# A change to a kernel

A Trainium2 kernel in raw Bass. Each change is traced through the code before it is run; then its result is given, and at the end why.

## The inputs

From the reference program:

~~~python
D_MODEL = 1024
BATCH = 1
SEQ = 256
DEPTH = 2
DEC_BATCH = 8
DEC_SEQ = 8
PAST_LEN = 1024
PAGE_SIZE = 128
HEAD_DIM = 64
N_MIX_HEADS = D_MODEL // HEAD_DIM
A_HEADS = 6
B_HEADS = 5
C_HEADS = N_MIX_HEADS - A_HEADS - B_HEADS
C_DK = 64
C_DV = HEAD_DIM
D_MIX = (A_HEADS + B_HEADS) * HEAD_DIM + C_HEADS * C_DV
D_FF = 2816
MOBA_BLOCK = 256
MOBA_TOPK = 3
MOBA_Q_BLOCK = 16
FOX_Q_BLOCK = 128
HGRN_CHUNK = 64
ROPE_THETA = 10000.0
FOX_BIAS_INIT = 2.0
EPS = 1e-6
NEG_BIG = -1e30
IN_SPLIT_SIZES = (A_HEADS * HEAD_DIM,) * 3 + (B_HEADS * HEAD_DIM,) * 3 + (B_HEADS,) + (C_HEADS * C_DK, C_HEADS * C_DK, C_HEADS * C_DV, C_HEADS * C_DV)
D_IN = sum(IN_SPLIT_SIZES)
kernel_name = 'hymba_moba_fox_hgrn2_macaron_step'
~~~

The reference program's inputs, by name, type and shape:

~~~text
x_prompt: float32 [1, 256, 1024]
x_sample: float32 [8, 8, 1024]
cache_moba_k: float32 [2, 80, 128, 6, 64]
cache_moba_v: float32 [2, 80, 128, 6, 64]
cache_fox_k: float32 [2, 80, 128, 5, 64]
cache_fox_v: float32 [2, 80, 128, 5, 64]
cache_fox_logf: float32 [2, 80, 128, 5]
state_hgrn: float32 [2, 8, 5, 64, 64]
page_table: int32 [8, 8]
norm_ffn1_g: float32 [2, 1024]
ffn1_w_gate: float32 [2, 1024, 2816]
ffn1_w_up: float32 [2, 1024, 2816]
ffn1_w_down: float32 [2, 2816, 1024]
norm_mix_g: float32 [2, 1024]
w_in: float32 [2, 1024, 3397]
fox_f_bias: float32 [2, 5]
hgrn_lb_logits: float32 [2, 320]
hgrn_norm_g: float32 [2, 64]
w_out: float32 [2, 1024, 1024]
norm_ffn2_g: float32 [2, 1024]
ffn2_w_gate: float32 [2, 1024, 2816]
ffn2_w_up: float32 [2, 1024, 2816]
ffn2_w_down: float32 [2, 2816, 1024]
norm_final_g: float32 [1024]
~~~

## The kernel

This version passes the check below. Parts that the changes do not touch are left out, as marked.

~~~python
import itertools
from contextlib import ExitStack
import numpy as np
import concourse.bass as bass
from concourse import mybir
F32 = mybir.dt.float32
F32R = mybir.dt.float32r
I32 = mybir.dt.int32
U32 = mybir.dt.uint32
ALU = mybir.AluOpType
ACT = mybir.ActivationFunctionType
AX = mybir.AxisListType
ds = bass.ds
D, SEQ, DEPTH, DB, DS = 1024, 256, 2, 8, 8
PAST, PAGE = 1024, 128
HD, AH, BH, CH = 64, 6, 5, 5
FF = 2816
NS = DB * DS
NT = SEQ + NS
KT_D = D // 128
FT = FF // 128
NPG = PAST // PAGE
NPOOL = DB * NPG * 5 // 4
BLK = 256
NBLK = PAST // BLK
EPS, NEG = 1e-6, -1e30
SCALE = HD ** -0.5
AW, BW = AH * HD, BH * HD
# ... lines 29 to 39 left out
T = {_n: _j for _j, _n in zip((0, 3, 6, 9, 12, 13, 16, 19, 22, 25, 28), ("qa", "qf", "ka", "kf", "ff", "qc", "fc", "gc", "va", "vf", "ic"))}
def _whole(n, *js):
    return [((_col[n] + 128 * j,), (T[n] + j,)) for j in js]
def _shared(low, high, at=256):
# ... lines 44 to 53 left out
Y_FIRST, Y_ROWS = (0, 128, NT - 128), (slice(0, 128), slice(0, 128), slice(128 - NS, 128))
# ... lines 55 to 117 left out
    for e, (g, at) in enumerate(((0, 0), (0, 8), (1, 0), (1, 8), (0, 16))):
# ... lines 119 to 127 left out
BLOCKS = DB * NBLK
def ring_units():
    order = []
    for L in range(DEPTH):
        order += [(L, "keys", 0, u) for u in range(3)]
        for i in range(BLOCKS):
            q, n = divmod(i, NBLK)
            if i + 1 < BLOCKS:
                order += [(L, "keys", i + 1, u) for u in range(3)]
            if q >= 1:
                order += {0: [], 1: [(L, "weights", q - 1, u) for u in range(3)], 2: [(L, "values", q - 1)], 3: [(L, "out", q - 1)]}[n]
            if i == LEVEL0:
                order += [(L, "sample", 0)]
            if i == END0:
# ... lines 142 to 153 stand in the diff
RING = 3
# ... lines 155 to 161 stand in the diff
        bank, act = ring_bank(*name), read_by_act(name)
        done[bank, act] = done.get((bank, act), 0) + 1
        reads[name] = done[bank, act]
        previous[name] = last.get(bank)
        last[bank] = name
    return reads, previous
READS, PREVIOUS = ring_reads()
class Chain:
    def __init__(self, eng, sem):
        self.eng, self.sem, self.base, self.n = eng, sem, 0, 0
# ... lines 172 to 176 left out
    def link(self, ins):
        self.mark(ins)
        self.catch_up()
# ... lines 180 to 185 left out
def trunk(nc, a, outs):
    ctx = ExitStack()
    with ctx:
        def sb(name, shape, dt=F32, into=ctx):
            return into.enter_context(nc.sbuf_tensor(name, shape, dt))
        def sem(name):
            return ctx.enter_context(nc.semaphore(name))
# ... lines 193 to 200 left out
        pages = sb("pages", [1, DB * NPG], I32)
# ... lines 202 to 209 left out
        with ExitStack() as r8:
            key_pages = sb("key_pages", [128, 4, 768], F32, r8)
# ... lines 212 to 228 left out
            hh = sb("hh", [128, FT, NT], F32R, r2)
            hl = sb("hl", [128, FT, NT], F32R, r2)
        P = sb("P", [128, 32 * NT + 64])
        pt = lambda n: P[:, n * NT:(n + 1) * NT]
        late_pages = P[:, 0:LATE * (AW + BW)].rearrange("p (n c) -> p n c", n=LATE)
        ROW_AT = [384 * n for n in (0, 2, 1, 3, 4)]
        p3 = lambda n: P[:, n * NT:(n + 3) * NT].rearrange("p (j t) -> p j t", j=3)
# ... lines 236 to 238 left out
        tokf = sb("tokf", [128, 3, BH])
        with ExitStack() as r6:
            oh = sb("oh", [128, 8, NT], F32R, r6)
            ol = sb("ol", [128, 8, NT], F32R, r6)
# ... lines 243 to 250 stand in the diff
        minus_max = sb("minus_max", [ROWS, DB, NBLK + 1])
        masked_max = sb("masked_max", [ROWS, NBLK + 1])
# ... lines 253 to 256 left out
        page_column = b[0][0:DB * NPG, 0:1 + DEPTH].bitcast(I32)
        past_logf = [b[1 + l][0:DB * NPG, 0:PAGE * BH] for l in range(DEPTH)]
        x_rows = [P[:, n * D:(n + 1) * D] for n in range(3)]
# ... lines 260 to 263 left out
        mixed = P[:, T["va"] * NT:(T["va"] + 8) * NT].rearrange("p (j t) -> p j t", j=8)
# ... lines 265 to 269 left out
        out_rows = idle[0:ROWS, 3640:3896]
        scaled = [tokp[0:ROWS, n // 2, 768 * (n % 2):768 * (n % 2) + 256] for n in range(NBLK)]
# ... lines 272 to 278 stand in the diff
        waited = sem("waited")
        small_in = sem("small_in")
# ... lines 281 to 289 left out
        vector_step, scalar_step = sem("vector_step"), sem("scalar_step")
# ... lines 291 to 309 left out
        rec_sigmoids_ready, rec_qk_ready, rec_logf_ready = (sem(n) for n in ("rec_sigmoids_ready", "rec_qk_ready", "rec_logf_ready"))
# ... lines 311 to 317 stand in the diff
        read_act = [sem(f"read_act{j}") for j in range(RING)]
        read_dve = [sem(f"read_dve{j}") for j in range(RING)]
        was_read = lambda *name: ((read_act if read_by_act(name) else read_dve)[ring_bank(*name)], READS[name])
# ... lines 321 to 323 left out
        keys_turned, block_scores_done, block_max_ready, row_max_ready, weights_ready = (
            sem(n) for n in ("keys_turned", "block_scores_done", "block_max_ready", "row_max_ready", "weights_ready"))
        products_cleared, forget_copied = sem("products_cleared"), sem("forget_copied")
        past_in, new_max_ready, new_weights_ready, factors_ready, weights_scaled = (
            sem(n) for n in ("past_in", "new_max_ready", "new_weights_ready", "factors_ready", "weights_scaled"))
# ... lines 329 to 333 left out
        out_hi_ready, out_lo_ready = sem("out_hi_ready"), sem("out_lo_ready")
# ... lines 335 to 341 stand in the diff
        wg = [a["ffn1_w_gate"], a["ffn2_w_gate"]]
# ... lines 343 to 353 left out
        def _(sp):
# ... lines 355 to 386 left out
            sp.dma_start(pages[:, :], a["page_table"].rearrange("(o b) n -> o (b n)", o=1)).then_inc(page_table_in, 16)
            sp.dma_start(K[:, 128:], a["consts"][:, 128:]).then_inc(tables_in, 16)
            sp.wait_ge(page_table_in, 16)
            for L in range(DEPTH):
# ... lines 391 to 394 left out
                for c in range(WIN_CHUNKS):
                    s = c % 2
                    parts, second = [], None
                    for j in range(min(2, WIN_TILES - 2 * c)):
                        cols, _ = TILES[2 * c + j]
                        w = 128 // len(cols)
                        parts.append((raw[s][:, :, 128 * j:128 * j + w], winv[:, ds(L * 8, 8), cols[0]:cols[0] + w]))
                        if len(cols) == 2:
                            second = raw[s][:, :, 128 * j + 64:128 * j + 128], winv[:, ds(L * 8, 8), cols[1]:cols[1] + 64]
                    fill(s, L * USES + OFF["win"] + c // 2, parts)
                    if second is not None:
# ... lines 406 to 426 stand in the diff
                        pv = outs[op].rearrange("l b (n p) h d -> p (l b n) (h d)", p=128)
                        sv = outs[os].rearrange("l b t h d -> l (b t) (h d)")
                        sp.dma_start(pv[:, ds(L * 2, 2), :], tokp[:, 0:2, g * 384:g * 384 + w]).then_inc(stored, 16)
# ... lines 430 to 443 stand in the diff
                store_tokens(KEY_OUTS, out_keys)
                sp.dma_start(outs["fox_logf_prompt"].rearrange("l b (n p) h -> p (l b n) h", p=128)[:, ds(L * 2, 2), :],
                             tokf[:, 0:2, :]).then_inc(out_keys, 16)
# ... lines 447 to 454 stand in the diff
                        if q == 1 and pg % 4 == 3:
                            sp.wait_ge(rows_copied_dve, L * 8 + 6)
                            sp.wait_ge(rows_copied_act, L * 7 + 6)
# ... lines 458 to 476 stand in the diff
                    fill(s, L * USES + USES, [(raw[s][:, :, :], gu_v(w)[:, ds(nl * 8, 8), 0:256])])
            for n in range(3):
# ... lines 479 to 482 left out
                dst = outs["y_prompt"].rearrange("b (n p) d -> (b n) p d", p=128)[n] if n < 2 else \
                    outs["y_sample"].rearrange("b t d -> (b t) d")
                sp.dma_start(dst, P[r0:r0 + rows, n * 1024:(n + 1) * 1024]).then_inc(f_out, 16)
# ... lines 486 to 492 stand in the diff
        def _(pool):
# ... lines 494 to 503 left out
            pool.wait_ge(past_sums_copied, 1)
# ... lines 505 to 517 stand in the diff
                    pool.dma_start(to[:, AW:AW + BW], vfv[:, ds(page + L * NPOOL, 1), :].rearrange("p a c -> p (a c)")).then_inc(landed, 16)
                def load_values(q, first, count):
                    for pg in range(first, first + count):
                        pool.wait_ge(values_used, (L * DB + q) * NPG + pg + 1)
                        load_page(q, pg, value_pages[:, pg, :], v_in[pg])
                def load_late_values(first, count):
# ... lines 524 to 534 stand in the diff
                pool.memset(a_blocks[:, :, :], 0.0).then_inc(products_cleared, 1)
                for i in range(BLOCKS):
                    q, n = divmod(i, NBLK)
                    if 6 <= i + 3 < BLOCKS:
                        add_past(i + 3)
                    if n >= 2 and 1 <= q < DB - 1:
                        load_values(q, 4 * (n - 2), 4)
                    if n < 2 and q == DB - 2:
# ... lines 543 to 548 stand in the diff
            def hi(s, use, nk=8, w=256, halves=0):
                act.wait_ge(raw_in[s], (use + 1) * 32)
# ... lines 551 to 553 left out
                act.activation(whi[s][:, 0:nk, 0:w], raw[s][:, 0:nk, 0:w], ACT.Copy).then_inc(hi_done[s], 1)
# ... lines 555 to 560 left out
            def split_x(w, dst, k):
# ... lines 562 to 565 left out
                act.activation(dst[:, k, :], xt(k), ACT.Copy, scale=gains[:, w * 8 + k:w * 8 + k + 1]).then_inc(xh_ready, 1)
# ... lines 567 to 619 left out
            for L in range(DEPTH):
# ... lines 621 to 623 left out
                def copy_rows(m):
# ... lines 625 to 627 left out
                    act.activation(tok(tt)[0:r, ROW_AT[g]:ROW_AT[g] + 384], PS[0:r, 7, 0:384], ACT.Copy).then_inc(rows_copied_act, 1)
                of = lambda n: b[n][:, :].rearrange("p (j t) -> p j t", j=3)
                done = lambda n: L * (WIN_TILES + 1) + 4 + PROJECTED[n]
                for c in range(2, WIN_CHUNKS):
                    hi(c % 2, L * USES + OFF["win"] + c // 2, 8, 256 if c < WIN_CHUNKS - 1 else 128,
                       L * sum(n % 2 == c % 2 for n in SHARED_CHUNKS) + sum(n % 2 == c % 2 and n <= c for n in SHARED_CHUNKS) if c in SHARED_CHUNKS else 0)
                    if c == 7:
                        act.wait_ge(win_used, done("qf"))
                        act.activation(p3(T["qf"]), p3(T["qf"]), ACT.Copy, scale=SCALE).then_inc(qf_scaled, 1)
                    if c == 9:
                        act.wait_ge(z_ready, L * 2 + 1)
                        act.activation(tmp[2][0:BH, :], tmp[1][0:BH, :], ACT.Exp, scale=-1.0).then_inc(z_exp, 1)
                        act.wait_ge(z_ready, L * 2 + 2)
                        act.activation(tmp[1][0:BH, :], tmp[2][0:BH, :], ACT.Ln).then_inc(z_exp, 1)
# ... lines 642 to 648 left out
                    if c == 12:
# ... lines 650 to 656 left out
                        act.activation(of(2), p3(T["gc"]), ACT.Sigmoid).then_inc(rec_sigmoids_ready, 1)
# ... lines 658 to 666 left out
                def copy_keys(i, u):
                    bank = ring_bank(L, "keys", i, u)
                    act.wait_ge(keys_turned, (L * BLOCKS + i) * 3 + u + 1)
                    if L * BLOCKS + i >= 2:
                        act.wait_ge(block_scores_done, L * BLOCKS + i - 1)
                    act.activation(keys_t[i % 2][:, 4 * u:4 * u + 4, :], PS[:, bank, :].rearrange("p (j c) -> p j c", j=4), ACT.Copy).then_inc(read_act[bank], 1)
# ... lines 673 to 686 left out
                def block_factors(q):
# ... lines 688 to 700 left out
                    for n in range(NBLK):
                        act.activation(scaled[n], weight_rows[:, 256 * n:256 * n + 256], ACT.Copy, scale=factors[:, n:n + 1]).then_inc(weights_scaled, 1)
                    act.activation(new_scaled, new_row_all[:, q, :], ACT.Copy, scale=factors[:, NBLK:NBLK + 1]).then_inc(weights_scaled, 1)
                def copy_weights(q):
# ... lines 705 to 709 left out
                    act.activation(weight_cols[:, 0:4, :], PS[:, bank, 0:4 * ROWS].rearrange("p (g c) -> p g c", g=4), ACT.Copy).then_inc(read_act[bank], 1)
# ... lines 711 to 717 left out
                def copy_probs(n):
# ... lines 719 to 721 left out
                    act.activation(probs_t[n % 2], PS[:, 6, 0:384], ACT.Copy).then_inc(prompt_probs_copied, 1)
# ... lines 723 to 734 left out
                def copy_cross():
                    act.wait_ge(level_products_ready, L * 9 + 9)
                    act.activation(a_cross[:, 0:2, :], PS[:, 5, 0:256].rearrange("p (h t) -> p h t", h=2), ACT.Copy).then_inc(cross_products_copied, 1)
                    act.activation(a_cross[:, 2:5, :], PS[:, 6, 0:384].rearrange("p (h t) -> p h t", h=3), ACT.Copy).then_inc(cross_products_copied, 1)
# ... lines 739 to 741 left out
                def copy_mean_squares():
                    for j in range(3):
                        bank = ring_bank(L, "squares", j)
                        act.wait_ge(rec_mean_squares_ready, L * 3 + j + 1)
                        act.activation(b[3][:, j * NT:(j + 1) * NT], PS[:, bank, 0:NT], ACT.Copy).then_inc(read_act[bank], 1)
                def rec_rstd():
                    for j in range(3):
                        act.wait_ge(*was_read(L, "squares", j))
                    ch.link(act.activation(b[3][:, :], b[3][:, :], ACT.Ln, bias=cst("eps"), scale=1.0 / HD))
                    act.activation(b[3][:, :], b[3][:, :], ACT.Exp, scale=-0.5).then_inc(rec_rstd_ready, 1)
                def prompt_out_hi():
# ... lines 753 to 758 stand in the diff
                    q, n = divmod(i, NBLK)
                    if i == END0 + 5:
                        copy_mean_squares()
                    if i + 1 < BLOCKS:
# ... lines 763 to 791 left out
                act.wait_ge(block_scores_done, (L + 1) * BLOCKS)
# ... lines 793 to 796 left out
                act.activation(oh[:, :, SEQ:NT], mixed[:, :, SEQ:NT], ACT.Copy).then_inc(out_hi_ready, 1)
                for p in range(4):
                    u = L * USES + OFF["wout"] + p
                    hi(0, u + 1, 4 if p < 3 else 8)
                    for k in (2 * p, 2 * p + 1):
# ... lines 802 to 804 left out
                        split_x(L * 3 + 2, xh, k)
                        n = L * KT_D + k
# ... lines 807 to 812 stand in the diff
            act.activation(rstd[:, 0:3], PS[:, 6, 0:3], ACT.Sqrt, bias=cst("eps"), scale=1.0 / D).then_inc(rms_ready, 1)
            act.wait_ge(rstd_ready, DEPTH * 3 + 1)
            for tt in range(3):
                r = Y_ROWS[tt]
                act.wait_ge(y_turned, tt + 1)
                act.activation(P[r, tt * 1024:tt * 1024 + 512], PS[r, tt, :], ACT.Copy, scale=rstd[r, tt:tt + 1]).then_inc(y_copied_act, 1)
        @block.vector
        def _(dve):
# ... lines 821 to 823 left out
            def give(s, n=1):
                dve.sem_inc(s, n)
# ... lines 826 to 838 left out
            def add_square(n):
                dve.wait_ge(squares_ready, n + 1)
                dve.tensor_tensor(sqsum[:, 0:NT], sqsum[:, 0:NT], tmp[n % 2][:, :], ALU.add).then_inc(squares_added, 1)
                dve.wait_ge(squares_added, n + 1)
            def accumulate(w, p, scale, s, use, after, squared=None, between=None):
                for j in range(2):
                    k = 2 * p + j
                    tile_done(dve, j, acc_ready, (w - 1) * 4 + p, s, use)
                    dve.scalar_tensor_tensor(xt(k), PS[:, 4 + k % 4, 0:NT], scale, xt(k), ALU.mult, ALU.add).then_inc(acc_used, 1)
# ... lines 848 to 864 left out
            def ffn(f, L, after):
# ... lines 866 to 870 left out
                def up(i, j):
# ... lines 872 to 876 left out
                    hs, ls = hh[:, ds(i * 2 + j, 1), :], hl[:, ds(i * 2 + j, 1), :]
                    t = tmp[2 + j][:, :].rearrange("p (o t) -> p o t", o=1)
                    link(dve.tensor_tensor(tmp[2 + j][:, :], tmp[2 + j][:, :], rstd[:, :], ALU.mult))
                    link(dve.tensor_scalar(hs, t, 1.0, None, ALU.mult))
                    dve.tensor_tensor(ls, t, hs.bitcast(F32), ALU.subtract).then_inc(h_done, 1)
# ... lines 882 to 886 left out
                    up(i, 1)
# ... lines 888 to 894 stand in the diff
                dve.wait_ge(rstd_ready, w0 + 1)
# ... lines 896 to 919 left out
            for l in range(DEPTH):
                dve.tensor_scalar(page_column[:, 1 + l:2 + l], page_column[:, 0:1], float(l * NPOOL), None, ALU.add).then_inc(page_rows_ready, 1)
# ... lines 922 to 937 left out
            for k in range(KT_D):
                dve.wait_ge(first_squares_ready, k + 1)
                dve.tensor_tensor(sqsum[:, 0:NT], sqsum[:, 0:NT], tmp[k % 4][:, :], ALU.add).then_inc(first_squares_added, 1)
# ... lines 941 to 968 left out
            for L in range(DEPTH):
# ... lines 970 to 974 left out
                def rope(n):
# ... lines 976 to 980 left out
                    dve.tensor_tensor(pt(ROPED[n]), t1[:, :], t2[:, :], ALU.add).then_inc(roped, 1)
# ... lines 982 to 986 left out
                def forget_exps():
                    dve.wait_ge(z_exp, L * 2 + 1)
                    dve.tensor_scalar(e2, e2, 1.0, None, ALU.add).then_inc(z_ready, 1)
# ... lines 990 to 1064 left out
                for t in range(WIN_TILES):
# ... lines 1066 to 1096 left out
                    if t == 23:
                        copy_rows(6)
                        if L == 0:
                            dve.wait_ge(lb_sig, 1)
                            link(dve.tensor_scalar(lbt[:, :, 3:6], lbt[:, :, 0:3], -1.0, 1.0, ALU.mult, ALU.add))
                            give(lower_bounds_ready)
# ... lines 1103 to 1108 left out
                        rec_keys(0)
                    if t % 2 == 1 and t // 2 + 2 < WIN_CHUNKS:
# ... lines 1111 to 1119 stand in the diff
                rec_keys(1)
                def copy_keys(i, u):
                    bank = ring_bank(L, "keys", i, u)
                    dve.wait_ge(keys_turned, (L * BLOCKS + i) * 3 + u + 1)
                    if L * BLOCKS + i >= 2:
                        dve.wait_ge(block_scores_done, L * BLOCKS + i - 1)
                    dve.tensor_copy(keys_t[i % 2][:, 4 * u:4 * u + 4, :], PS[:, bank, :].rearrange("p (j c) -> p j c", j=4)).then_inc(read_dve[bank], 1)
# ... lines 1127 to 1133 left out
                def block_stats(i):
                    q, n = divmod(i, NBLK)
                    dve.wait_ge(block_scores_done, L * BLOCKS + i + 1)
# ... lines 1137 to 1155 left out
                def copy_weights(q):
# ... lines 1157 to 1161 left out
                    dve.tensor_copy(weight_cols[:, 4:8, :], PS[:, bank, 0:4 * ROWS].rearrange("p (g c) -> p g c", g=4)).then_inc(read_dve[bank], 1)
                    bank = ring_bank(L, "weights", q, 2)
                    dve.wait_ge(weights_turned, 3 * Q + 3)
                    dve.tensor_copy(weight_cols[0:NS, 8, :], PS[0:NS, bank, 0:ROWS]).then_inc(read_dve[bank], 1)
                def scale_outputs(q):
# ... lines 1167 to 1171 left out
                    dve.tensor_scalar(out_rows, PS[0:ROWS, bank, 0:256], row_stats[:, 1:2], None, ALU.mult).then_inc(read_dve[bank], 1)
                def copy_outputs(q):
# ... lines 1174 to 1181 left out
                    dve.tensor_copy(mixed[half[1], 0, cols], PS[half[1], bank, ROWS + 48:ROWS + 56]).then_inc(read_dve[bank], 1)
                    dve.wait_ge(*was_read(L, "out", q))
                    ch.catch_up()
                    give(outputs_copied)
                def prompt_mask(h):
# ... lines 1187 to 1189 left out
                    dve.tensor_tensor(probs[h % 4], PS[:, 5, 0:384], cst("causal"), ALU.add).then_inc(prompt_scores_read, 1)
# ... lines 1191 to 1203 left out
                def copy_prompt_out(pr):
                    r = slice(0, 128) if pr < 5 else slice(0, 64)
                    dve.wait_ge(prompt_out_ready, L * NH + min(2 * pr + 2, NH))
                    c = 256 * (pr % 2)
                    dve.tensor_copy(mixed[r, pr, 0:SEQ], PS[r, 7, c:c + SEQ]).then_inc(prompt_out_copied, 1)
                lm = cst("lmask").rearrange("p (l t) -> p l t", l=LEVELS + 1).bitcast(I32)
                def take_samples():
# ... lines 1211 to 1213 left out
                    dve.copy_predicated(
                        a_samples[:, 0:2, :], lm[0:NS, LEVELS:LEVELS + 1, 0:NS].to_broadcast([NS, 2, NS]),
                        PS[0:NS, bank, 0:2 * NS].rearrange("p (h t) -> p h t", t=NS)).then_inc(read_dve[bank], 1)
                def take_diagonal():
# ... lines 1218 to 1222 left out
                    for g in range(3):
                        nh = 2 if g < 2 else 1
# ... lines 1225 to 1228 left out
                    dve.wait_ge(*was_read(L, "sample", 0))
# ... lines 1230 to 1279 left out
                def copy_end_keys():
                    for tt in range(3):
# ... lines 1282 to 1284 left out
                        dve.tensor_copy(end_keys_t[0:r, tt, :], PS[0:r, bank, 0:384]).then_inc(read_dve[bank], 1)
                def spread():
                    dve.wait_ge(level_products_ready, L * 9 + 9)
                    for e in range(CH):
                        dve.tensor_tensor(spread_values[e].rearrange("p (b e) -> p b e", b=DB),
                                          toks[0:NS, 4 * 384 + HCOL[e]:4 * 384 + HCOL[e] + 64].rearrange("p (o e) -> p o e", o=1).to_broadcast([NS, DB, 64]),
                                          cst("seqof")[0:NS, :].rearrange("p (b o) -> p b o", o=1).to_broadcast([NS, DB, 64]),
                                          ALU.mult).then_inc(spread_values_ready, 1)
                def copy_prompt_state():
                    bank = ring_bank(L, "prompt_state")
                    dve.wait_ge(prompt_state_ready, L + 1)
                    ch.mark(dve.tensor_copy(prompt_state[:, 0:2, :], PS[:, bank, 0:128].rearrange("p (j e) -> p j e", j=2)))
                    dve.tensor_copy(prompt_state[64:128, 2, :], PS[64:128, bank, 128:192]).then_inc(read_dve[bank], 1)
                    dve.wait_ge(*was_read(L, "prompt_state"))
                    ch.catch_up()
                    give(prompt_state_copied)
                    dve.wait_ge(rec_out_ready, L + 1)
                    for j in range(3):
                        r, n = (slice(0, 128), 128) if j < 2 else (slice(64, 128), 64)
# ... lines 1304 to 1318 stand in the diff
                        ch.mark(dve.scalar_tensor_tensor(V(4)[:, j, :], PS[:, 5 + j, 0:NT], gh[:, L:L + 1], V(3)[:, j, :], ALU.mult, ALU.mult))
                    ch.catch_up()
# ... lines 1321 to 1324 left out
                    give(mixed_ready)
# ... lines 1326 to 1328 left out
                for i in range(BLOCKS):
# ... lines 1330 to 1343 left out
                    if i == END0 + 1:
# ... lines 1345 to 1352 stand in the diff
                        copy_prompt_out((6, 8, 10, 12, 14, 15).index(i))
# ... lines 1354 to 1363 left out
                    if i == END0 - 2:
# ... lines 1365 to 1399 left out
            for tt in range(3):
                r = Y_ROWS[tt]
                dve.wait_ge(y_turned, 3 + tt + 1)
                dve.tensor_scalar(P[r, tt * 1024 + 512:tt * 1024 + 1024], PS[r, 3 + tt, :], rstd[r, tt:tt + 1], None, ALU.mult).then_inc(y_copied_dve, 1)
        @block.tensor
        def _(te):
            ident = cst("ident")
            def dense(out, wslot, cols, rhs, ktiles, start, stop, x_ready=None):
                hs, ls = rhs
# ... lines 1409 to 1422 left out
            def ffn(f, L):
# ... lines 1424 to 1428 left out
                def gate_up(i, first):
                    n0 = L * 2 * FT + f * FT + i * 2
                    for s in range(2):
                        chunk(s, u0 + i)
                        for j in range(2):
                            te.wait_ge(gate_scaled if s == 0 else up_used, n0 + j + 1)
                            dense(PS[:, 2 * s + j, 0:NT], s, slice(128 * j, 128 * j + 128), x, kts, True, True,
                                  (xl_ready, w * KT_D) if first and s == 0 and j == 0 else None).then_inc(w_free[s] if j else (gate_ready, up_ready)[s], 1)
# ... lines 1437 to 1471 left out
            def turn_y(ks, bank):
                te.wait_ge(y_scaled, ks[-1] + 1)
                for tt in range(3):
                    for k in ks:
                        at = k * NT + Y_FIRST[tt]
# ... lines 1477 to 1502 left out
            for L in range(DEPTH):
# ... lines 1504 to 1510 left out
                def turn_rows(m):
# ... lines 1512 to 1521 left out
                    for j in range(3):
                        at = (t0 + j) * NT + tt * 128
                        last = te.transpose(PS[0:r, 6 + m % 2, 128 * j:128 * j + 128], P[:, at:at + r], ident)
                    last.then_inc(rows_turned, 1)
                def turn_forget():
# ... lines 1527 to 1529 left out
                    for tt in range(3):
                        at, r = T["ff"] * NT + tt * 128, 128 if tt < 2 else NS
                        te.transpose(PS[0:r, 5, 8 * tt:8 * tt + BH], P[0:BH, at:at + r], ident[0:BH, 0:BH])
                    te.transpose(PS[0:NS, 5, 24:24 + BH], ncn[:, SEQ:NT], ident[0:BH, 0:BH]).then_inc(forget_turned, 1)
# ... lines 1534 to 1582 left out
                def ring(*name):
                    if PREVIOUS[name]:
                        te.wait_ge(*was_read(*PREVIOUS[name]))
                    settle(te)
                    return ring_bank(*name)
                def turn_keys(i, u):
                    q, n = divmod(i, NBLK)
                    bank = ring(L, "keys", i, u)
# ... lines 1591 to 1605 stand in the diff
                for u in range(3):
                    turn_keys(0, u)
                turn_rows(14)
                def block_scores(i):
                    q, n = divmod(i, NBLK)
                    Q = L * DB + q
                    for u in range(3):
                        te.wait_ge(*was_read(L, "keys", i, u))
                    if L * BLOCKS + i >= 2:
                        te.wait_ge(weights_ready, L * BLOCKS + i - 1)
                    settle(te)
                    o = [PS[32 * g:32 * g + w, 3 + n % 2, 256 * (n // 2):256 * (n // 2) + 256] for g, w in enumerate(GROUP_ROWS)]
# ... lines 1618 to 1622 left out
                def turn_weights(q):
# ... lines 1624 to 1633 left out
                    te.transpose(PS[0:NS, bank, 0:ROWS], new_scaled, ident[0:ROWS, 0:ROWS]).then_inc(weights_turned, 1)
                def values(q):
                    Q = L * DB + q
                    for u in range(3):
                        te.wait_ge(*was_read(L, "weights", q, u))
                    bank = ring(L, "values", q)
                    groups = [slice(32 * g, 32 * g + w) for g, w in enumerate(GROUP_ROWS)]
                    for pg in range(NPG):
                        late = q == DB - 1 and pg < LATE
                        page = (late_pages if late else value_pages)[:, pg, :]
# ... lines 1644 to 1656 left out
                def turn_outputs(q):
                    te.wait_ge(*was_read(L, "values", q))
# ... lines 1659 to 1686 left out
                def prompt_out(n):
                    pr, hf = divmod(n, 2)
                    te.wait_ge(prompt_probs_copied, L * NH + n + 1)
                    if pr and hf == 0:
                        te.wait_ge(prompt_out_copied, L * 6 + pr)
# ... lines 1692 to 1763 left out
                def rec_state_sums():
                    te.wait_ge(states_in, L * 48 + 48)
# ... lines 1766 to 1773 left out
                def prompt_states():
                    for tt in range(2):
                        te.wait_ge(*was_read(L, "end_keys", tt))
# ... lines 1777 to 1783 left out
                def state_products():
                    te.wait_ge(*was_read(L, "end_keys", 2))
                    te.wait_ge(spread_values_ready, L * CH + CH)
                    for j in range(3):
                        bank = ring(L, "states", j)
                        for e, (je, hf) in enumerate(HEADS5):
                            if je == j:
                                r = slice(64 * hf, 64 * hf + 64)
                                last = te.matmul(PS[r, bank, :], end_keys_t[0:NS, 2, HCOL[e]:HCOL[e] + 64], spread_values[e], start=True, stop=True)
                        last.then_inc(state_products_ready, 1)
# ... lines 1794 to 1801 left out
                for i in range(BLOCKS):
# ... lines 1803 to 1821 left out
                    if i == END0:
                        turn_end_keys()
                    if i == END0 + 1:
                        rec_own_sums()
# ... lines 1826 to 1838 stand in the diff
                    for dp in range(2):
                        for s in range(2):
# ... lines 1841 to 1845 left out
                            for j in range(2):
                                if s == 0:
                                    te.wait_ge(acc_used, L * 24 + 8 + m * 4 + 2 * dp + j + 1)
                                last = dense(PS[:, 4 + 2 * dp + j, 0:NT], s, slice(128 * j, 128 * j + 128), (oh, ol), kts, s == 0, s == 1)
                                if j == 1:
# ... lines 1851 to 1856 stand in the diff
                last = te.matmul(PS[:, 6, tt:tt + 1], sqsum[:, Y_FIRST[tt]:Y_FIRST[tt] + 128], cst("ones")[:, 0:1], start=True, stop=True)
# ... lines 1858 to 1862 left out
OUTS = [("y_prompt", (1, SEQ, D)), ("y_sample", (DB, DS, D)),
        ("moba_k_prompt", (DEPTH, 1, SEQ, AH, HD)), ("moba_v_prompt", (DEPTH, 1, SEQ, AH, HD)),
        ("fox_k_prompt", (DEPTH, 1, SEQ, BH, HD)), ("fox_v_prompt", (DEPTH, 1, SEQ, BH, HD)),
        ("fox_logf_prompt", (DEPTH, 1, SEQ, BH)), ("hgrn_state_prompt", (DEPTH, 1, CH, HD, HD)),
# ... lines 1867 to 1869 left out
def kernel(**inputs):
# ... lines 1871 to 1878 left out
    outs = {n: nc.dram_tensor("out_" + n, s, F32, kind="ExternalOutput").ap() for n, s in OUTS}
# ... lines 1880 to 1882 left out
~~~

## The check

Each version is built for the chip and then run in the instruction-level simulator with its race detector on. The run must end, and the outputs must be finite and agree with the reference within bounds. A version can fail by a data race, a semaphore race, a deadlock, NaN or inf, wrong values, a read of memory that it has not written, or a refusal by the build. The simulator fills memory that was never written with NaN and refuses most reads of bytes that still belong to an earlier tile.

## Change 1, to the kernel above

~~~diff
--- before.py
+++ after.py
@@ -142,12 +142,11 @@
                 order += [(L, "end_keys", tt) for tt in range(3)]
             if i == END0 + 2:
                 order += [(L, "prompt_state")]
-            if i == END0 + 3:
-                order += [(L, "states", j) for j in range(3)]
             if i == END0 + 4:
                 order += [(L, "squares", j) for j in range(3)]
         q = DB - 1
         order += [(L, "weights", q, u) for u in range(3)] + [(L, "values", q), (L, "out", q)]
+        order += [(L, "states", j) for j in range(3)]
     return order
 LEVEL0 = 15
 END0 = LEVEL0 + 9
@@ -155,7 +154,7 @@
 UNIT = {name: n for n, name in enumerate(ring_units())}
 ring_bank = lambda *name: UNIT[name] % RING
 def read_by_act(name):
-    return name[1] == "squares" or name[1] == "keys" and name[3] != 1 or name[1] == "weights" and name[3] == 0
+    return name[1] in ("squares", "states") or name[1] == "keys" and name[3] != 1 or name[1] == "weights" and name[3] == 0
 def ring_reads():
     reads, previous, done, last = {}, {}, {}, {}
     for name in ring_units():
@@ -243,8 +242,6 @@
         b = [sb(f"b{i}", [128, 3 * NT]) for i in range(5)]
         end_keys_t = sb("end_keys_t", [128, 3, 384])
         states = sb("states", [128, 3, DB, 64])
-        early_pages = states[:, :, :, :].rearrange("p j b e -> p (j b e)").rearrange("p (n c) -> p n c", n=2)
-        EARLY = (4, 5)
         new_row_all = sb("new_row_all", [ROWS, DB, NS])
         gate_bias = sb("gate_bias", [ROWS, NBLK + 1])
         gate_sums = sb("gate_sums", [64, 4, NBLK])
@@ -272,7 +269,8 @@
         new_scaled = toks[0:ROWS, 0:NS]
         past_of = past[:, :].rearrange("p (l h b g) -> p l b g h", l=DEPTH, h=BH, b=DB)
         newb = b[4][0:NS, 0:DB * ROWS].rearrange("p (b c) -> p b c", b=DB)
-        spread_values = [x[0:NS, 0:512] for x in (b[0], P[:, T["qc"] * NT:], P[:, T["fc"] * NT:], b[3], b[2])]
+        state_sums = P[:, 0:3 * 512].rearrange("p (j b e) -> p j b e", j=3, b=DB)
+        spread_values = [P[0:NS, at:at + 512] for at in ((T["kf"] + 2) * NT, T["qc"] * NT, T["qc"] * NT + 512, T["qc"] * NT + 1024, (T["ic"] + 2) * NT)]
         a_blocks = idle[:, 2352:2352 + CH * 256].rearrange("p (h t) -> p h t", h=CH)
         a_cross = idle[:, 0:CH * 128].rearrange("p (h t) -> p h t", h=CH)
         PS = ctx.enter_context(nc.psum_tensor("PS", [128, 8, 512], F32))
@@ -311,7 +309,9 @@
         decay_logs_ready, decays_ready, level_factors_ready, level_products_ready, level_products_taken, cross_products_copied = (sem(n) for n in ("decay_logs_ready", "decays_ready", "level_factors_ready", "level_products_ready", "level_products_taken", "cross_products_copied"))
         end_keys_ready, end_keys_turned, end_keys_copied, rec_out_ready, rec_squares_ready, rec_mean_squares_ready, rec_rstd_ready, rec_out_done, mixed_ready = (
             sem(n) for n in ("end_keys_ready", "end_keys_turned", "end_keys_copied", "rec_out_ready", "rec_squares_ready", "rec_mean_squares_ready", "rec_rstd_ready", "rec_out_done", "mixed_ready"))
-        spread_values_ready, sample_states_done, states_in = (sem(n) for n in ("spread_values_ready", "sample_states_done", "states_in"))
+        spread_values_ready, states_decayed, sample_states_done, states_in = (
+            sem(n) for n in ("spread_values_ready", "states_decayed", "sample_states_done", "states_in"))
+        out_samples = sem("out_samples")
         prompt_state_ready, prompt_state_copied, state_products_ready = (sem(n) for n in ("prompt_state_ready", "prompt_state_copied", "state_products_ready"))
         k_in = [sem(f"k_in{j}") for j in range(4)]
         v_in = [sem(f"v_in{j}") for j in range(NPG)]
@@ -335,7 +335,6 @@
         y_turned, y_copied_act, y_copied_dve, f_out = sem("y_turned"), sem("y_copied_act"), sem("y_copied_dve"), sem("y_out")
         first_squares_ready, first_squares_added = sem("first_squares_ready"), sem("first_squares_added")
         out_tok, out_keys, out_st = sem("out_tok"), sem("out_keys"), sem("out_state")
-        early_k_in = sem("early_k_in")
         squares_ready, squares_added = sem("squares_ready"), sem("squares_added")
         block = ctx.enter_context(nc.Block())
         SMALL = DEPTH * 6
@@ -406,21 +405,17 @@
                         sp.dma_start(*second).then_inc(second_half_in[s], 16)
                 kmv = a["cache_moba_k"].rearrange("l n p h d -> p (l n) (h d)")
                 kfv = a["cache_fox_k"].rearrange("l n p h d -> p (l n) (h d)")
-                def load_page(q, pg, to, landed):
-                    page = sp.value_load(pages[0:1, q * NPG + pg:q * NPG + pg + 1], min_val=0, max_val=NPOOL - 1)
-                    sp.dma_start(to[:, 0:AW], kmv[:, ds(page + L * NPOOL, 1), :].rearrange("p a c -> p (a c)")).then_inc(landed, 16)
-                    sp.dma_start(to[:, AW:AW + BW], kfv[:, ds(page + L * NPOOL, 1), :].rearrange("p a c -> p (a c)")).then_inc(landed, 16)
                 def key_page(q, pg):
                     Q, s = L * DB + q, pg % 4
                     if q == 0 and pg < 4:
                         for w in range(2):
                             sp.wait_ge(split_done[w], L * USES + OFF["wout"] + 1)
-                    elif q == 1 and pg < 2:
-                        sp.wait_ge(keys_turned, 3 * (L * BLOCKS) + 2 + pg)
                     else:
                         block, a_ = divmod(Q * NPG + pg - 4, 2)
                         sp.wait_ge(keys_turned, 3 * block + 2 + a_)
-                    load_page(q, pg, key_pages[:, s, :], k_in[s])
+                    page = sp.value_load(pages[0:1, q * NPG + pg:q * NPG + pg + 1], min_val=0, max_val=NPOOL - 1)
+                    sp.dma_start(key_pages[:, s, 0:AW], kmv[:, ds(page + L * NPOOL, 1), :].rearrange("p a c -> p (a c)")).then_inc(k_in[s], 16)
+                    sp.dma_start(key_pages[:, s, AW:AW + BW], kfv[:, ds(page + L * NPOOL, 1), :].rearrange("p a c -> p (a c)")).then_inc(k_in[s], 16)
                 def store_tokens(groups, stored):
                     for g in groups:
                         op, os, w = TOKEN_OUTS[g]
@@ -430,14 +425,12 @@
                         sp.dma_start(sv[ds(L, 1), :, :].rearrange("l t c -> (l t) c"), toks[0:NS, g * 384:g * 384 + w]).then_inc(stored, 16)
                 def load_states():
                     sp.wait_ge(win_used, L * (WIN_TILES + 1) + WIN_TILES + 5)
+                    if L:
+                        sp.wait_ge(out_samples, L * 48)
                     for j, hs in enumerate((0, 2, 3)):
                         sp.dma_start(states[:, j, :, :],
                                      a["state_hgrn"][ds(L, 1), :, hs:hs + 2, :, :].rearrange("l b h d e -> (l h d) b e")
                                      ).then_inc(states_in, 16)
-                if L:
-                    sp.wait_ge(out_st, L * 96)
-                for n, pg in enumerate(EARLY):
-                    load_page(0, pg, early_pages[:, n, :], early_k_in)
                 sp.wait_ge(forget_copied, L + 1)
                 sp.wait_ge(rows_copied_dve, L * 8 + 3)
                 sp.wait_ge(rows_copied_act, L * 7 + 3)
@@ -447,8 +440,7 @@
                 sp.dma_start(outs["fox_logf_sample"].rearrange("l b t h -> l (b t) h")[ds(L, 1), :, :].rearrange("l t h -> (l t) h"),
                              tokf[0:NS, 2, :]).then_inc(out_keys, 16)
                 for pg in range(NPG):
-                    if pg not in EARLY:
-                        key_page(0, pg)
+                    key_page(0, pg)
                 for q in range(1, DB):
                     for pg in range(NPG):
                         key_page(q, pg)
@@ -458,19 +450,20 @@
                             store_tokens((VALUE_OUTS[pg // 4],), out_tok)
                         if (q, pg) == (3, 3):
                             load_states()
+                state_heads = ((0, 0), (2, 0), (4, 64))
                 sp.wait_ge(prompt_state_copied, L + 1)
-                sp.wait_ge(sample_states_done, L + 1)
-                for j, (hs, p0) in enumerate(((0, 0), (2, 0), (4, 64))):
-                    nh = 2 - p0 // 64
-                    sp.dma_start(outs["hgrn_state_prompt"][ds(L, 1), 0, hs:hs + nh, :, :].rearrange("l h d e -> (l h d) e"),
+                for j, (hs, p0) in enumerate(state_heads):
+                    sp.dma_start(outs["hgrn_state_prompt"][ds(L, 1), 0, hs:hs + 2 - p0 // 64, :, :].rearrange("l h d e -> (l h d) e"),
                                  prompt_state[p0:128, j, :]).then_inc(out_st, 16)
-                    sp.dma_start(outs["hgrn_state_sample"][ds(L, 1), :, hs:hs + nh, :, :].rearrange("l b h d e -> (l h d) b e"),
-                                 states[p0:128, j, :, :]).then_inc(out_st, 16)
                 sp.wait_ge(keys_turned, (L + 1) * BLOCKS * 3)
                 for m in range(4):
                     wout_chunks(L, m)
                 with sp.Fori(0, GU) as i:
                     gu_chunk(1, L, i)
+                sp.wait_ge(sample_states_done, L * 3 + 3)
+                for j, (hs, p0) in enumerate(state_heads):
+                    sp.dma_start(outs["hgrn_state_sample"][ds(L, 1), :, hs:hs + 2 - p0 // 64, :, :].rearrange("l b h d e -> (l h d) b e"),
+                                 states[p0:128, j, :, :]).then_inc(out_samples, 16)
                 down_chunks(1, L)
                 nl = L * -1 + 1
                 for s, w in ((0, wg[0]), (1, wu[0])):
@@ -486,7 +479,8 @@
             sp.wait_ge(f_out, 48)
             sp.wait_ge(out_tok, 4 * 16 * DEPTH)
             sp.wait_ge(out_keys, 6 * 16 * DEPTH)
-            sp.wait_ge(out_st, 6 * 16 * DEPTH)
+            sp.wait_ge(out_st, 3 * 16 * DEPTH)
+            sp.wait_ge(out_samples, 3 * 16 * DEPTH)
             for s in range(2):
                 sp.wait_ge(raw_in[s], 32 * (DEPTH * USES + 1))
         @block.gpsimd
@@ -505,13 +499,12 @@
             for L in range(DEPTH):
                 def add_past(i):
                     q, n = divmod(i, NBLK)
-                    if i < 3:
+                    if i < 2:
                         pool.wait_ge(pads_cleared, L + 1)
                     else:
                         pool.wait_ge(keys_turned, 3 * (L * BLOCKS + i - 1))
                     pg = 2 * (n % 2)
-                    to = early_pages if i == 2 else key_pages[:, pg:pg + 2, :]
-                    pool.tensor_copy(to[:, :, AW + BW:AW + BW + BH], past_of[:, L, q, 2 * n:2 * n + 2, :]).then_inc(past_in, 1)
+                    pool.tensor_copy(key_pages[:, pg:pg + 2, AW + BW:AW + BW + BH], past_of[:, L, q, 2 * n:2 * n + 2, :]).then_inc(past_in, 1)
                 def load_page(q, pg, to, landed):
                     page = pool.value_load(pages[0:1, q * NPG + pg:q * NPG + pg + 1], min_val=0, max_val=NPOOL - 1)
                     pool.dma_start(to[:, 0:AW], vmv[:, ds(page + L * NPOOL, 1), :].rearrange("p a c -> p (a c)")).then_inc(landed, 16)
@@ -524,11 +517,11 @@
                     pool.wait_ge(prompt_scores_ready, (L + 1) * NH)
                     for pg in range(first, first + count):
                         load_page(DB - 1, pg, late_pages[:, pg, :], v_in[pg])
-                for i in range(3):
-                    add_past(i)
+                add_past(0)
+                add_past(1)
                 pool.wait_ge(win_used, L * (WIN_TILES + 1) + WIN_TILES + 5)
                 settle(pool)
-                for i, first, count in ((3, 0, 2), (4, 2, 2), (5, 4, 2)):
+                for i, first, count in ((2, 0, 1), (3, 1, 1), (4, 2, 2), (5, 4, 2)):
                     load_values(0, first, count)
                     add_past(i)
                 load_values(0, 6, 2)
@@ -543,6 +536,13 @@
                         load_late_values(3 * n, 3 - n)
                     if n == 2 and q == DB - 1:
                         load_values(q, LATE, NPG - LATE)
+                pool.wait_ge(states_decayed, L + 1)
+                for j in range(3):
+                    r = slice(0, 128) if j < 2 else slice(64, 128)
+                    pool.wait_ge(*was_read(L, "states", j))
+                    if j:
+                        pool.wait_ge(sample_states_done, L * 3 + j)
+                    pool.tensor_tensor(states[r, j, :, :], states[r, j, :, :], state_sums[r, j, :, :], ALU.add).then_inc(sample_states_done, 1)
         @block.scalar
         def _(act):
             ch = Chain(act, scalar_step)
@@ -753,6 +753,11 @@
                     act.wait_ge(mixed_ready, L + 1)
                     act.wait_ge(prompt_out_copied, L * 6 + 6)
                     act.activation(oh[:, :, 0:SEQ], mixed[:, :, 0:SEQ], ACT.Copy).then_inc(out_hi_ready, 1)
+                def copy_state_sums(j):
+                    r = slice(0, 128) if j < 2 else slice(64, 128)
+                    bank = ring_bank(L, "states", j)
+                    act.wait_ge(state_products_ready, L * 3 + j + 1)
+                    act.activation(state_sums[r, j, :, :], PS[r, bank, :].rearrange("p (b e) -> p b e", b=DB), ACT.Copy).then_inc(read_act[bank], 1)
                 copy_keys(0, 0)
                 copy_keys(0, 2)
                 for i in range(BLOCKS):
@@ -807,6 +812,8 @@
                         if n >= 2:
                             act.wait_ge(squares_added, n - 1)
                         act.activation(tmp[k % 2][:, :], xt(k), ACT.Square).then_inc(squares_ready, 1)
+                    if p < 3:
+                        copy_state_sums(p)
                 ffn(1, L, xh if L + 1 < DEPTH else None)
             ch.link(act.activation(junk[:, :], cst("eps"), ACT.Sqrt))
             act.wait_ge(ms_ready, DEPTH * 3 + 1)
@@ -888,7 +895,7 @@
                 if f == 1:
                     dve.wait_ge(out_tok, L * 64 + 64)
                     dve.wait_ge(out_keys, L * 96 + 96)
-                    dve.wait_ge(out_st, L * 96 + 96)
+                    dve.wait_ge(out_st, L * 48 + 48)
                 if w0:
                     lo(1, u0)
                 norm(w0)
@@ -1111,9 +1118,6 @@
                         c = t // 2 + 2
                         lo(c % 2, L * USES + OFF["win"] + c // 2, 8, 256 if c < WIN_CHUNKS - 1 else 128)
                     if t == 23:
-                        if L:
-                            dve.wait_ge(out_st, L * 96)
-                        link(dve.memset(early_pages[:, :, AW + BW:], 0.0))
                         link(dve.memset(key_pages[:, :, AW + BW:], 0.0))
                         give(pads_cleared)
                 give(win_used)
@@ -1304,15 +1308,7 @@
                         ch.mark(dve.tensor_tensor(states[r, j, :, :], states[r, j, :, :],
                                                   state_decay[r, j, :].rearrange("p (b o) -> p b o", o=1).to_broadcast([n, DB, 64]), ALU.mult))
                     ch.catch_up()
-                def sample_states():
-                    for j in range(3):
-                        r = slice(0, 128) if j < 2 else slice(64, 128)
-                        bank = ring_bank(L, "states", j)
-                        dve.wait_ge(state_products_ready, L * 3 + j + 1)
-                        dve.tensor_tensor(states[r, j, :, :], states[r, j, :, :], PS[r, bank, :].rearrange("p (b e) -> p b e", b=DB), ALU.add).then_inc(read_dve[bank], 1)
-                    for j in range(3):
-                        dve.wait_ge(*was_read(L, "states", j))
-                    give(sample_states_done)
+                    give(states_decayed)
                 def rec_outputs():
                     dve.wait_ge(rec_rstd_ready, L + 1)
                     for j in range(3):
@@ -1345,8 +1341,6 @@
                         copy_end_keys()
                     if i == END0 + 3:
                         copy_prompt_state()
-                    if i == END0 + 4:
-                        sample_states()
                     if i + 1 < BLOCKS:
                         copy_keys(i + 1, 1)
                     if i in (6, 8, 10, 12, 14, 15):
@@ -1591,15 +1585,11 @@
                     for j in range(4):
                         a_, pr = divmod(4 * u + j, 6)
                         pg = 2 * n + a_
-                        early = q == 0 and pg in EARLY
-                        if (j == 0 or pr == 0) and early:
-                            te.wait_ge(early_k_in, (L + 1) * 64)
-                        elif j == 0 or pr == 0:
-                            skipped = L + 1 if q or pg > EARLY[-1] else L
-                            te.wait_ge(k_in[pg % 4], ((L * DB + q) * 2 + pg // 4 + 1 - (skipped if pg % 4 < 2 else 0)) * 32)
+                        if j == 0 or pr == 0:
+                            te.wait_ge(k_in[pg % 4], ((L * DB + q) * 2 + pg // 4) * 32 + 32)
                         if u == 0 and j == 0:
                             te.wait_ge(past_in, L * BLOCKS + i + 1)
-                        last = te.transpose(PS[:, bank, 128 * j:128 * j + 128], (early_pages[:, pg - EARLY[0], :] if early else key_pages[:, pg % 4, :])[:, 128 * pr:128 * pr + 128], ident)
+                        last = te.transpose(PS[:, bank, 128 * j:128 * j + 128], key_pages[:, pg % 4, 128 * pr:128 * pr + 128], ident)
                     last.then_inc(keys_turned, 1)
                 turn_rows(12)
                 turn_rows(13)
@@ -1826,13 +1816,12 @@
                     if i == END0 + 2:
                         rec_state_sums()
                         prompt_states()
-                    if i == END0 + 3:
-                        state_products()
                     if i == END0 + 4:
                         mean_squares()
                 turn_weights(DB - 1)
                 values(DB - 1)
                 turn_outputs(DB - 1)
+                state_products()
                 te.wait_ge(out_lo_ready, L * 2 + 2)
                 settle(te)
                 with te.Fori(0, 2) as m:
@@ -1851,6 +1840,8 @@
                                     last.then_inc(w_free[s], 1)
                                 elif s == 1:
                                     last.then_inc(acc_ready, 1)
+                for j in range(3):
+                    te.wait_ge(*was_read(L, "states", j))
                 ffn(1, L)
             te.wait_ge(sqsum_ready, DEPTH * 3 + 1)
             for tt in range(3):
~~~

### Trace

1. The diff, in order.
- `ring_units` moves the three `states` units from END0+3 to the end of a layer. `read_by_act` makes ACT their reader.
- `early_pages` and `EARLY` go. `state_sums` is new, at `P[:, 0:1536]`. The five `spread_values` move from `b[0]`, `b[3]`, `b[2]` and P to P only.
- New semaphores are `states_decayed` and `out_samples`; `early_k_in` goes.
- SP drops the early pages and its special cases. `load_states` waits `out_samples`, and the sample store moves after the `gu_chunk` loop.
- Pool changes the `add_past` order and gains three adds `states += state_sums`.
- ACT gains `copy_state_sums`.
- DVE loses `sample_states` and its early memset, changes its `out_st` counts and gives `states_decayed`.
- PE drops the early counts, calls `state_products` after `turn_outputs(DB - 1)`, and waits for the states reads before `ffn(1, L)`.

2. Ring banks. Three units leave the middle of the order, one full turn of RING = 3, so later banks keep their residues. If weights 0 of q = 7 has index m, values is m+3, out m+4 and states m+5 to m+7. The states units therefore follow weights 2, values and out in their banks, and `ring` waits for those readers. ACT's reads per bank keep ring order: states come after all keys, weights and squares of the layer and before the next layer's keys. Counts and order agree.

3. Key pages. For q = 0, pg = 4 the formula gives block 0, a_ = 0, hence `keys_turned` 2. Page 0 supplies j = 0 to 5, which units 0 and 1 finish. For pg = 5 the count is 3. At q = 7, pg = 7 of layer 0, 7*8+3 = 59 gives block 29, a_ = 1, value 90, the end of that block. Each slot receives 32 per page and two pages per q, so PE's `((L*DB+q)*2+pg//4)*32+32` is 32, then 64, then 96. `add_past(2)` waits `keys_turned` 3*(2-1) = 3, block 0 finished, before touching slots 0 and 1. The pad columns begin at 704, where page DMAs end. These close.

4. Does Pool's new start stall? Value page 0 now precedes `add_past(2)`, which PE needs for block 2. The first increments of `values_used` stand in lines left out; nothing printed ties them to block 2.

5. Spread rows. NT = 320, so the offsets are 11*320 = 3520 to 4032, 4160 to 5696, and 9600 to 10112. The late loads cover 3+2 = 5 pages of 704 columns, ending at 3520. `mixed` covers 7040 to 9600. P ends at 10304. All are disjoint. DVE writes each before `spread_values_ready`, and PE waits L*5+5. The last uses of the old tile contents are partly in omitted lines.

6. Are `end_keys_t` rows still intact at the later matmuls? `oh` and `ol` sit in scope `r6`, which closes before `b`. In a stack layout they take 20480 bytes. The five `b` take 19200, so `end_keys_t` would share its first 1280 bytes, floats 0 to 319 of its first plane. `state_products` reads plane 2, from float 768. `states`, at byte 23808, lies beyond `ol`. Moving the spread rows off `b` avoids `oh` too. This closes.

7. Writes to `state_sums`. Bytes 0 to 6143 of P held late pages. ACT waits `state_products_ready`, raised by PE after `values(DB - 1)`; the Trainium skill's TensorE page states that matmuls complete in program order. The late reads are therefore over. ACT copies fp32 PSUM to SBUF, and Pool then sees only SBUF, as it must.

8. Pool's adds wait for `states_decayed`, given after `ch.catch_up()`, and for ACT's read of bank j. Neither the product nor the decay can be missing. Partitions 64 to 127 of plane 2 match on both sides. SP waits `sample_states_done` 3, then 6, before storing. The next layer's load waits `out_samples` 48. The final waits are 96 for each state store semaphore.

9. Deadlock around the moved store: SP has issued all wout and gate/up chunks before that wait. ACT needs state products, already issued by PE ahead of wout, and Pool needs ACT. PE's added wait protects banks 0 to 2 from `gate_up`. No cycle appears in the printed lines.

10. Who else owns the bytes of `state_sums` after ACT fills them? `hh = sb("hh", [128, FT, NT], F32R, r2)` and `hl` belong to scope `r2`. The next printed line, `P = sb("P", ...)`, is back at outer indentation, after `r2` has closed. This is the same overlay idiom as `r6`. `hh` is 22*320*4 = 28160 bytes, the pair 56320, and P 41216. P therefore starts where `r2` started and lies under `hh`/`hl`. If `hh` comes first in `r2`, hh tiles 0 to 4 cover `state_sums`. `ffn` with f = 1 waiting for `out_tok` and `out_keys` before it proceeds supports this: token buffers follow P in the same overlay.

11. Is Pool's read of `state_sums` ordered before DVE's `hs` write in `ffn(1, L)`? At i = 0, j = 0, `hs` is `hh[:, ds(0, 1), :]`. DVE's printed path waits `out_tok` 64, `out_keys` 96, `out_st` 48, then PE's gate/up results. PE had waited `was_read(L, "states", j)`, which covers ACT's copies only. `out_st` now counts only prompt state stores, issued after `prompt_state_copied`, so it no longer implies `sample_states_done`. `gu_chunk` runs before SP's wait on Pool. None of these includes Pool's tensor_tensor.

12. The first ordering that includes Pool is SP's `sp.wait_ge(sample_states_done, L * 3 + 3)` ahead of `down_chunks(1, L)`. The hh tiles are all produced by gate/up before down can consume them. So that wait protects the next layer's P and the final y rows, but comes too late for hh. Pool may read `state_sums` j = 0 while DVE writes hh tile 0, with no semaphore path. The Trainium skill's overview says engines run in parallel unless a semaphore separates them, and that unsynchronised access to one memory is a hazard.

13. The remaining uncertainty is the start of `r2`, in omitted lines: if another tensor of 6144 bytes or more precedes `hh` there, the shared bytes belong to that tensor instead. Counts, banks and queues otherwise hold. The strongest finding is the unordered Pool read against DVE's hidden-activation writes. It can arise in layer 0, before any wrong value reaches an output, so a data race is the forecast. For a pass, the riskiest access would be this same Pool read, which no printed line closes.

Verdict before the run: it fails with a data race (chance of passing: 33 in 100).

### Result

The version failed with a data race.

~~~text
RaceCondition: Single-core race (core 0)
WRITE(hh) without proper synchronization with prior op READ(P) which is Pool instruction #170, but this WRITE is only synchronized with Pool instructions through #162.
Prior Instruction I-4636 :  PL TensorTensor wait:S[read_act0]>=25 out=[dt.float32@states_set:[[1536, 128], [1, 512]]] in=[dt.float32@states_set:[[1536, 128], [1, 512]], dt.float32@P_set:[[10304, 128], [1, 512]]] op=AluOpType.add  update:S[sample_states_done]++1
Current Instruction I-9441 : DVE TensorScalarPtr wait:S[vector_step]>=316 out=[dt.float32r@hh_set:[[7040, 128], [1, 320]]] in=[dt.float32@tmp2_set:[[320, 128], [1, 320]], 1] op0=AluOpType.mult reverse0=False op1=AluOpType.bypass reverse1=False apply_transpose=False is_tensor_scalar_addr=False is_scalar_tensor_tensor=False is_tensor_tensor_scan=False negate_second_output=False  update:S[vector_step]++1
~~~

## Trying a fix

Steps 10 to 12 found this. Pool #170, I-4636, is an add whose second input in P is `state_sums`; I-9441 is DVE's `hs` write, ordered only after Pool #162. DVE needs the layer's third `sample_states_done` before `ffn(1, L)` writes `hh`; `out_st` no longer supplies it.

~~~diff
--- before.py
+++ after.py
@@ -897,4 +897,5 @@
                     dve.wait_ge(out_keys, L * 96 + 96)
                     dve.wait_ge(out_st, L * 48 + 48)
+                    dve.wait_ge(sample_states_done, L * 3 + 3)
                 if w0:
                     lo(1, u0)
~~~

The count L * 3 + 3 covers all three Pool adds of the layer, so every `hh` and `hl` write follows their reads. The next layer's increments follow DVE's `states_decayed`, hence this wait. ACT's three copies precede its own `ffn(1, L)` and should need only output-projection work that DVE has already finished, so a deadlock looks unlikely. The main risk is a left-out dependence or a second race hidden by the first. Chance of passing: 84 in 100.

The patched version passed the check.

The run confirms the count L * 3 + 3 and shows neither the deadlock nor the hidden race that the forecast feared; the patched version was not run on a chip. The patch cures the fault. It gives up the overlap of Pool's three adds with DVE's `lo(1, u0)` and `norm(w0)`, which stand between the wait and the `hh` writes. The forecast's view of ACT's work leaned on left-out lines.

## Why change 1 failed

The deciding rule comes from the message and from the Trainium skill's overview: engines run in parallel unless a semaphore separates them, and unsynchronised access to one memory is a hazard. Before the change there was no `state_sums`: DVE added straight from PSUM, and its `out_st` wait of 96 per layer followed SP's wait on `sample_states_done`. A chip could add hidden activations into the stored state; how often is not run.

The trace in hindsight. The forecast of a data race was right. Steps 10 to 12 decided it and hold: the overlay of `P` on `hh`, then the search for any wait that includes Pool. The recounts agree: `hh` is 22*320*4 = 28160 bytes, `state_sums` is 1536*4 = 6144 bytes a partition, 4.8 tiles of 1280, and both final store waits are 96. Step 13's doubt about what begins `r2` is settled as far as the message goes: `hh` and the `P` bytes that Pool reads overlap. The message's wait, `read_act0` at 25, marks the j = 0 add of layer 0: by the printed ring order the three states units stand in banks 0 to 2, and the one in bank 0 is ACT's 25th read there. Steps 4, 5 and 10 leaned partly on left-out lines. The doubts of steps 4 and 5 raised no other error in the patched version.

To carry over. When a scratch view is placed in a tensor overlaid with a later phase's buffer and its last reader runs on another engine than the later writer, check that the later writer is ordered after that reader's completion, directly or through other engines' waits, and not only after the copy that filled the scratch. Recheck also any store count that used to imply it.
